# A change to a kernel

A Trainium2 kernel in raw Bass. Each change is traced through the code before it is run; then its result is given, and at the end why.

## The inputs

From the reference program:

~~~python
D_MODEL = 2048
BATCH = 1
SEQ = 256
DEPTH = 1
MLA_HEADS = 8
MLA_Q_RANK = 512
MLA_KV_RANK = 256
MLA_NOPE_DIM = 128
MLA_ROPE_DIM = 64
MLA_V_DIM = 128
MLA_QK_DIM = MLA_NOPE_DIM + MLA_ROPE_DIM
MLA_Q_BLOCK = 128
MOBA_HEADS = 8
MOBA_HEAD_DIM = 128
MOBA_BLOCK = 256
MOBA_TOPK = 3
MOBA_Q_CHUNK = 32
MLA_WIDTH = MLA_HEADS * MLA_V_DIM
MOBA_WIDTH = MOBA_HEADS * MOBA_HEAD_DIM
MIX_WIDTH = MLA_WIDTH + MOBA_WIDTH
IN_SPLITS = (MLA_Q_RANK, MLA_KV_RANK, MLA_ROPE_DIM, MOBA_WIDTH, MOBA_WIDTH, MOBA_WIDTH)
IN_PROJ_DIM = sum(IN_SPLITS)
FFN_DIM = 5632
ROPE_THETA = 10000.0
NORM_EPS = 1e-6
NEG_INF = -1e30
kernel_name = "hymba_mla_moba_macaron_block"
_drawn_inputs = setup_inputs
def setup_inputs(seed: int = 0) -> dict:
    key = jax.random.key(seed)
    ks = jax.random.split(key, 24)
    def w(k, fan_in, fan_out):
        return jax.random.normal(k, (DEPTH, fan_in, fan_out), jnp.float32) * fan_in ** -0.5
    def g(k, n):
        return 1.0 + 0.02 * jax.random.normal(k, (DEPTH, n), jnp.float32)
    return {
        "x": jax.random.normal(ks[0], (BATCH, SEQ, D_MODEL), jnp.float32),
        "ffn1_pre_g": g(ks[1], D_MODEL),
        "ffn1_w_gate": w(ks[2], D_MODEL, FFN_DIM),
        "ffn1_w_up": w(ks[3], D_MODEL, FFN_DIM),
        "ffn1_w_down": w(ks[4], FFN_DIM, D_MODEL),
        "ffn1_post_g": g(ks[5], D_MODEL),
        "mix_pre_g": g(ks[6], D_MODEL),
        "w_in": w(ks[7], D_MODEL, IN_PROJ_DIM),
        "mla_q_norm_g": g(ks[8], MLA_Q_RANK),
        "mla_kv_norm_g": g(ks[9], MLA_KV_RANK),
        "mla_w_uq": w(ks[10], MLA_Q_RANK, MLA_HEADS * MLA_QK_DIM),
        "mla_w_ukv": w(ks[11], MLA_KV_RANK, MLA_HEADS * (MLA_NOPE_DIM + MLA_V_DIM)),
        "mla_out_g": g(ks[12], MLA_WIDTH),
        "moba_out_g": g(ks[13], MOBA_WIDTH),
        "w_out": w(ks[14], MIX_WIDTH, D_MODEL),
        "mix_post_g": g(ks[15], D_MODEL),
        "ffn2_pre_g": g(ks[16], D_MODEL),
        "ffn2_w_gate": w(ks[17], D_MODEL, FFN_DIM),
        "ffn2_w_up": w(ks[18], D_MODEL, FFN_DIM),
        "ffn2_w_down": w(ks[19], FFN_DIM, D_MODEL),
        "ffn2_post_g": g(ks[20], D_MODEL),
    }
def setup_inputs(seed=0):
    import zlib
    import numpy as np
    out = dict(_drawn_inputs(seed))
    spreads = {}
    factors = {'ffn1_pre_g': 3.056,
     'ffn1_post_g': 4.423,
     'mla_q_norm_g': 6.387,
     'mla_kv_norm_g': 4.056,
     'mla_out_g': 22.667,
     'moba_out_g': 21.73,
     'mix_post_g': 10.629,
     'ffn2_pre_g': 19.875,
     'ffn2_post_g': 35.069}
    for name, (base, spread) in spreads.items():
        noise = np.random.default_rng([zlib.crc32(name.encode()), seed]).standard_normal(out[name].shape)
        drawn = base * np.exp(spread * noise) if base else spread * noise
        out[name] = __import__('jax').numpy.asarray(drawn.astype(out[name].dtype))
    for name, factor in factors.items():
        out[name] = (out[name] * factor).astype(out[name].dtype)
    return out
~~~

## The kernel

This version passes the check below. Parts that the changes do not touch are left out, as marked.

~~~python
from collections import namedtuple
from contextlib import ExitStack
import numpy as np
import concourse.bass as bass
from concourse import mybir
P = 128
TILES = 2
TOKENS = P * TILES
D = 2048
DC = D // P
FFN = 5632
FB = 256
N_FB = FFN // FB
FC = FFN // P
HEADS = 8
# ... lines 16 to 19 left out
BANK = 512
# ... lines 21 to 33 left out
IN_BLOCKS, UQ_BLOCKS, UKV_BLOCKS, OUT_BLOCKS = 8, 4, 4, 4
# ... lines 35 to 41 left out
OUT = UKV + UKV_BLOCKS
# ... lines 43 to 48 left out
B_UQ = B_IN + IN_BLOCKS
B_UKV = B_UQ + UQ_BLOCKS
B_OUT = B_UKV + UKV_BLOCKS
# ... lines 52 to 58 left out
T_GU2 = T_UKV + UKV_BLOCKS
# ... lines 60 to 84 left out
O_P3, O_P1, O_P7, O_P6, O_P2, O_P5, O_P4 = range(5, 12)
# ... lines 86 to 88 left out
OP_COUNT = {O_P3: 1, O_P1: 2, O_P7: 3, O_P6: 4, O_P2: 5}
OP_SLOT = {O_P1: 0, O_P3: 1, O_P7: 0, O_P6: 1, O_P5: 0, O_P2: 1, O_P4: 0}
# ... lines 91 to 93 left out
OP_BANK = {O_P1: X_BANK, O_P6: X_BANK, O_P5: X_BANK, O_P3: Y_BANK, O_P2: Y_BANK, O_P7: Z_BANK, O_P4: Z_BANK}
R11, R12, R21, R22 = range(4)
OP_RAW = {O_P1: R11, O_P3: R22, O_P7: R22, O_P6: R11, O_P5: R12, O_P2: R21, O_P4: R21}
def build_layer(nc, x, xT_in, stream, paired, gains, post_gains, rope, out):
    ctx = ExitStack()
    with ctx:
# ... lines 100 to 167 left out
        with ExitStack() as s:
            part0 = sb("part0", [P, TILES, BANK], F32, s)
# ... lines 170 to 179 left out
        rs_rows = part0[:, 0, 0:TOKENS].rearrange("p (t n) -> p t n", t=TILES)
        junk_mix = probs[:, 0, 0:256].bitcast(BF16)
        banks = ctx.enter_context(nc.psum_tensor("banks", [P, 8, BANK], F32))
# ... lines 183 to 195 left out
        piece_used = sem("piece_used")
# ... lines 197 to 205 left out
        taken = sem("taken")
# ... lines 207 to 241 left out
        probs_turned = sem("probs_turned")
# ... lines 243 to 271 left out
        def pair_act(op, a):
            if op in (O_P1, O_P2, O_P4):
                k, t = {O_P1: (0, 0), O_P2: (1, 0), O_P4: (1, 1)}[op]
# ... lines 275 to 296 left out
        def _(sp):
# ... lines 298 to 393 left out
            for n in range(UKV_BLOCKS):
# ... lines 395 to 452 left out
        def _(act):
# ... lines 454 to 456 left out
                    act.wait_ge(piece_used, pc.index - 1)
                nc.scalar.activation(w_hi[:, pc.split, 0:width], raw[:, pc.slot, 0:width], ACT.Copy)\
                  .then_inc(hi_ready, 1)
            def turn_high(turn, k, chunks=range(4)):
                if turn == 0:
                    act.wait_ge(xT_landed[k], 16)
                else:
                    act.wait_ge(quad_turned, 4 * (turn - 1) + k + 1)
                for j in chunks:
                    c = 4 * k + j
                    nc.scalar.activation(act_split(turn, c)[0], turned_chunk(turn, c), ACT.Copy,
                                         scale=gain[:, DC * turn + c:DC * turn + c + 1]).then_inc(act_hi_ready, 1)
            squares = [0]
            def square(of, scratch, tile, col):
                if squares[0]:
                    act.wait_ge(squared, squares[0])
                nc.scalar.activation(scratch, of, ACT.Square, accum_out=sumsq[:, tile, col:col + 1])\
                  .then_inc(squared, 1)
                squares[0] += 1
            def gate(stage, b, parity):
                first, job = (B_GU1, R_PRE1) if stage == GU1 else (B_GU2, R_PRE2)
                if not (isinstance(b, int) and b == 0):
                    act.wait_ge(taken, 2 * first + 2 * b)
                for t in range(TILES):
                    nc.scalar.activation(silu[:, t, :], result(parity, t)[:, 0:FB], ACT.Silu,
                                         scale=rs[:, job, t:t + 1]).then_inc(silu_ready, 1)
            def plain_high(stage, v, k):
                if k == L1 and v.first:
                    free = stage + 7
                elif k == L1:
                    free = used(stage, v.u - 1, L4)
                elif k == L2 and v.first:
                    free = stage + 8
                elif k == L2:
                    free = used(stage, v.u - 1, L5)
                else:
                    free = used(stage, v.u, {L3: L1, L4: L2, L5: L3}[k])
                turn = plain_turn(v, k)
                act.wait_ge(plain_landed[turn], plain_fills(stage, v, k) * 16)
                act.wait_ge(piece_used, free)
                nc.scalar.activation(w_hi[:, turn, :], plain_raw(v, k), ACT.Copy).then_inc(hi_ready, 1)
            def operand_high(stage, v, op):
                if op in (O_P3, O_P1, O_P2):
                    q = OP_RAW[op]
                    act.wait_ge(pair_landed[q], v.u * 16 + 16 * ffn(stage) * (UNITS - 1))
                if op == O_P3 and not v.first:
                    act.wait_ge(piece_used, used(stage, v.u - 1, O_P2))
                elif op == O_P1 and not v.first:
                    act.wait_ge(piece_used, used(stage, v.u - 1, O_P4))
                elif op == O_P7:
                    act.wait_ge(sum_ready, per_unit(stage, v.u, 3, 1))
                    act.wait_ge(op_used, per_unit(stage, v.u, 4, OP_COUNT[O_P1]))
                elif op == O_P6:
                    act.wait_ge(sum_ready, per_unit(stage, v.u, 3, 3))
                    act.wait_ge(op_used, per_unit(stage, v.u, 4, OP_COUNT[O_P3]))
                elif op == O_P5:
                    act.wait_ge(sum_ready, per_unit(stage, v.u, 3, 2))
                    act.wait_ge(op_used, per_unit(stage, v.u, 4, OP_COUNT[O_P7]))
                elif op == O_P2:
                    act.wait_ge(op_used, per_unit(stage, v.u, 4, OP_COUNT[O_P6]))
                elif op == O_P4:
                    act.wait_ge(lo_ready, made(stage, v.u, SUM4))
                    act.wait_ge(piece_used, used(stage, v.u, O_P5))
                nc.scalar.activation(op_hi[:, OP_SLOT[op], :], op_raw(op), ACT.Copy)\
                  .then_inc(hi_ready if op in MADE else op_hi_ready, 1)
            def keep_part(stage, v, to, op):
                if op == O_P1 and not v.first:
                    act.wait_ge(taken, v.u * 4 + 2 * (B_GU1 if stage == GU1 else B_GU2))
                if op in USED:
                    act.wait_ge(piece_used, used(stage, v.u, op))
                else:
                    act.wait_ge(op_used, per_unit(stage, v.u, 4, OP_COUNT[op]))
                nc.scalar.copy(to, banks[:, OP_BANK[op], :]).then_inc(part_kept, 1)
            def gate_mixed(stage, order, part, mixes):
                act.wait_ge(taken, order * 2 + 2 * (B_GU1 if stage == GU1 else B_GU2))
                for t in range(TILES):
                    act.wait_ge(block_mixed, mixes + t)
                    nc.scalar.activation(silu[:, t, :], part[:, t, 0:FB], ACT.Silu).then_inc(silu_ready, 1)
            def unit(stage, v, last=False):
                u = v.u
# ... lines 537 to 545 stand in the diff
                operand_high(stage, v, O_P5)
                keep_part(stage, v, part0[:, 1, :], O_P6)
                operand_high(stage, v, O_P2)
                plain_high(stage, v, L4)
                keep_part(stage, v, part1[:, 0, :], O_P5)
                operand_high(stage, v, O_P4)
                gate_mixed(stage, u * 2, part1, per_unit(stage, u, 4, 1))
                plain_high(stage, v, L5)
                if not last:
                    operand_high(stage, unit_behind(v), O_P3)
                keep_hidden(stage, u * 2 + 1, u * 2)
                if not last:
                    plain_high(stage, unit_behind(v), L1)
                    operand_high(stage, unit_behind(v), O_P1)
            def keep_hidden(stage, b, order):
                first = T_GU1 if stage == GU1 else T_GU2
                act.wait_ge(turned, order + (first + 1))
                nc.scalar.copy(hidT[:, bass.ds(2 * b, 2), :],
                               banks[:, 4, :].rearrange("p (c n) -> p c n", c=2)).then_inc(kept, 1)
            def gate_up(stage, turn):
                if turn == 0:
                    for j in range(4):
                        if j == 0:
                            act.wait_ge(first_landed, 16)
                        elif j == 2:
                            act.wait_ge(raw_landed[0], 16)
                        nc.scalar.activation(w_hi[:, 0, quarter(j)], raw[:, 0, quarter(j)], ACT.Copy)\
                          .then_inc(chunk_hi_ready if j < 3 else hi_ready, 1)
                        if j == 0:
                            act.wait_ge(gains_landed, 16)
                        turn_high(turn, 0, (j,))
                    act.wait_ge(raw_landed[1], 16)
                    for half in range(2):
                        cols = slice(half * PIECE // 2, (half + 1) * PIECE // 2)
                        nc.scalar.activation(w_hi[:, 1, cols], raw[:, 1, cols], ACT.Copy)\
                          .then_inc(hi_ready if half else chunk_hi_ready, 1)
                        if half == 0:
                            turn_high(turn, 1, (0, 1))
                else:
                    turn_high(turn, 0)
                turn_high(turn, 1, range(4) if turn else (2, 3))
                take_high(piece(stage + 2))
                turn_high(turn, 2)
                if turn:
                    take_high(piece(stage + 3))
                turn_high(turn, 3)
                if turn == 0:
                    for t in range(TILES):
                        take_high(piece(stage + 3 + t))
                        act.wait_ge(rows_landed[t], 16)
                        square(rows[:, t, :], junk[:, :], t, 0)
                    take_high(piece(stage + 5))
                else:
                    for t in range(TILES):
                        square(rows[:, t, :], junk[:, :], t, 0)
                    take_high(piece(stage + 4))
                    take_high(piece(stage + 5))
                act.wait_ge(rs_ready, rs_of(R_PRE1 if stage == GU1 else R_PRE2))
                gate(stage, 0, 0)
                take_high(piece(stage + 6))
                take_high(piece(stage + 7))
                keep_hidden(stage, 0, 0)
                act.wait_ge(norm_step, 5 * ffn(stage) + 5)
                act.wait_ge(piece_used, stage + 6)
                nc.scalar.copy(act_hi[:, 0:W_CHUNKS, :].rearrange("p c n -> p (c n)"),
                               normed[:, :, :, :].rearrange("p a o n -> p (a o n)")).then_inc(pair_hi_ready, 1)
                nc.scalar.copy(pair_hi[:, :, :, :], normed_sum[:, :, :, :]).then_inc(pair_hi_ready, 1)
                v = unit_at(0, 0)
                operand_high(stage, v, O_P3)
                operand_high(stage, v, O_P1)
                plain_high(stage, v, L1)
                act.wait_ge(piece_used, stage + 8)
                gate(stage, 1, 1)
                unit(stage, v)
                with act.Fori(0, (UNITS - 3) // 2) as i:
                    unit(stage, unit_at(i, 1))
                    unit(stage, unit_at(i + 1, 0))
                unit(stage, LAST_UNIT, True)
            def take_high_down(pc, n):
                act.wait_ge(raw_landed[pc.slot], 16 * (pc.fills + 1))
# ... lines 626 to 649 left out
            def down(gu_stage, stage):
                take_high_down(piece(stage), 0)
                take_high_down(piece(stage + 1), 1)
                gate_mixed(gu_stage, N_FB - 1, part0, per_unit(gu_stage, UNITS - 1, 4, 3))
# ... lines 654 to 673 left out
            def keep_qk(j):
                act.wait_ge(turned, T_QK + 1 + j)
                for t in range(TILES):
                    ins = nc.scalar.copy(qkT[:, bass.ds(4 * j, 4), tile_of(t)],
                                         banks[:, 4 + t, :].rearrange("p (h n) -> p h n", h=4))
                ins.then_inc(kept, 1)
            def latent_high(first, chunks, bank, g):
                for c in range(chunks):
                    nc.scalar.activation(lat_hi[:, first + c, :],
                                         banks[:, bank + c // 2, (c % 2) * TOKENS:(c % 2 + 1) * TOKENS],
                                         ACT.Copy, scale=gain[:, g + c:g + c + 1]).then_inc(lat_hi_ready, 1)
            def square_latent(tiles_taken, cols, col):
                act.wait_ge(taken, tiles_taken)
                for t in range(TILES):
                    square(lat[:, t, cols], junk_mix[:, 0:cols.stop - cols.start], t, col)
            def keep_q2(j):
                act.wait_ge(turned, T_UQ + j + 1)
                for t in range(TILES):
                    b = banks[:, 4 + t, :].rearrange("p (h n) -> p h n", h=4)
                    nc.scalar.copy(q2T[:, 2 * j:2 * j + 2, tile_of(t)], b[:, 0:2, :])
                    ins = nc.scalar.copy(q2pT[:, j, tile_of(t)], b[:, 2, :])
                ins.then_inc(kept, 1)
            def keep_k2(j):
                act.wait_ge(turned, T_UKV + j + 1)
                for t in range(TILES):
                    b = banks[:, 4 + t, :].rearrange("p (h n) -> p h n", h=4)
                    ins = nc.scalar.copy(k2T[:, 2 * j:2 * j + 2, tile_of(t)], b[:, 0:2, :])
                ins.then_inc(kept, 1)
            def mix_in():
                turn_high(1, 0)
                turn_high(1, 1)
                take_high(piece(IN + 2))
                turn_high(1, 2)
                take_high(piece(IN + 3))
                turn_high(1, 3)
                for t in range(TILES):
                    square(rows[:, t, :], junk[:, :], t, 0)
                take_high(piece(IN + 4), 4 * LAT)
                take_high(piece(IN + 5), 4 * LAT)
                take_high(piece(IN + 6), 4 * LAT)
                take_high(piece(IN + 7), 4 * LAT)
                act.wait_ge(turned, T_CQ + 1)
                latent_high(0, QC, 4, G_Q)
                take_high(piece(IN + 8))
                take_high(piece(IN + 9))
                square_latent(2 * B_IN + 2, slice(0, Q_RANK), 3)
                square_latent(2 * B_IN + 4, slice(Q_RANK, Q_RANK + KV_RANK), 2)
                take_high(piece(IN + 10))
                take_high(piece(IN + 11))
                act.wait_ge(turned, T_CKV + 1)
                latent_high(QC, KVC, 6, G_KV)
                nc.scalar.copy(k2pT[:, :, :], banks[:, 7, :].rearrange("p (v n) -> p v n", v=2)).then_inc(kept, 1)
                with act.Fori(0, 2) as n:
                    for e in range(2):
                        for i in range(4):
                            take_high(piece(IN + 12 + 4 * e + i, n, 8))
                        keep_qk(2 * n + e)
                for i in range(4):
                    take_high(piece(IN + 28 + i))
            def take_high_half(pc, half):
                cols = slice(half * PIECE // 2, (half + 1) * PIECE // 2)
                if half == 0:
                    act.wait_ge(raw_landed[pc.slot], 16 * (pc.fills + 1))
                    act.wait_ge(piece_used, pc.index - 1)
                ins = nc.scalar.activation(w_hi[:, pc.split, cols], raw[:, pc.slot, cols], ACT.Copy)
                if half == 1:
                    ins.then_inc(hi_ready, 1)
            def latent_up():
                uq_width = QC * 2 * (HD + ROPE)
                for j in range(UQ_BLOCKS):
                    take_high(piece(UQ + j), uq_width)
                keep_q2(0)
                take_high(piece(UKV), KVC * BANK)
                keep_q2(1)
                take_high(piece(UKV + 1), KVC * BANK)
                keep_q2(2)
                take_high(piece(UKV + 2), KVC * BANK)
                keep_q2(3)
                take_high(piece(UKV + 3), KVC * BANK)
                keep_k2(0)
# ... lines 754 to 762 stand in the diff
                act.wait_ge(shifted, u + 1)
                if u >= 2:
                    act.wait_ge(probs_turned, u - 1)
                    act.wait_ge(totalled, u - 1)
                nc.scalar.activation(probs[:, a, 0:P], masked[:, a, 0:P], ACT.Exp, bias=shift[:, a, 0:1],
                                     scale=scale, accum_out=total[:, a, 0:1])
                nc.scalar.activation(probs[:, a, P:], masked[:, a, P:], ACT.Exp, bias=shift[:, a, 1:2],
                                     scale=scale, accum_out=total[:, a, 1:2]).then_inc(probs_ready, 1)
            def keep_probs(u):
                a = u % 2
                act.wait_ge(probs_turned, u + 1)
                if u >= 2:
                    act.wait_ge(head_ready, u - 1)
                nc.scalar.copy(probsT[:, a, :], banks[:, 2 + a, 0:3 * P]).then_inc(probs_kept, 1)
            def square_heads(half, t):
                act.wait_ge(head_out, (half + 1) * HEADS)
                square(heads[:, t, half * D // 2:(half + 1) * D // 2], rot_a[:, :].bitcast(BF16), t, half)
            def attention():
                for u in range(2, 2 * HEADS + 2):
                    if u >= 3:
                        keep_probs(u - 2)
                    if u < 2 * HEADS:
                        exponentials(u)
                    if u in (HEADS, HEADS + 1):
                        take_high_half(piece(OUT), u - HEADS)
                    if u in (HEADS + 4, HEADS + 5):
                        take_high_half(piece(OUT + 1), u - HEADS - 4)
                    if u in (HEADS + 2, HEADS + 3):
                        square_heads(0, u - HEADS - 2)
                    if u in (HEADS + 6, HEADS + 7):
                        turn_high(2, 0, ((0, 1), (2, 3))[u - HEADS - 6])
                    if u == HEADS + 9:
                        turn_high(2, 1)
                for t in range(TILES):
                    square_heads(1, t)
            def square_out(n):
                for t in range(TILES):
                    if t == 0:
                        act.wait_ge(tile0_done, FC + n + 1)
                    else:
                        act.wait_ge(piece_used, OUT + 4 * n + 4)
                    square(result(n, t), junk[:, 0:BANK], t, n)
            def mix_out():
                take_high(piece(OUT + 2))
                turn_high(2, 2)
                take_high(piece(OUT + 3))
                turn_high(2, 3)
                for n in range(1, OUT_BLOCKS):
                    take_high(piece(OUT + 4 * n))
                    take_high(piece(OUT + 4 * n + 1))
                    square_out(n - 1)
                    take_high(piece(OUT + 4 * n + 2))
                    take_high(piece(OUT + 4 * n + 3))
                take_high(piece(GU2))
                square_out(OUT_BLOCKS - 1)
                take_high(piece(GU2 + 1))
            act.dma_start(gain[:, :], gains).then_inc(gains_landed, 16)
            gate_up(GU1, 0)
            down(GU1, DOWN1)
            take_high(piece(IN))
            square_down(DOWN1, 1)
            take_high(piece(IN + 1))
            mix_in()
            latent_up()
            attention()
            mix_out()
            gate_up(GU2, 3)
            down(GU2, DOWN2)
            take_high_last(piece(PIECES - 1))
            square_last()
        @block.vector
        def _(dve):
            def take_low(pc, width=PIECE):
                dve.wait_ge(hi_ready, pc.index + 1)
                nc.vector.tensor_tensor(w_lo[:, pc.split, 0:width], raw[:, pc.slot, 0:width],
                                        w_hi[:, pc.split, 0:width], ALU.subtract).then_inc(lo_ready, 1)
            def turn_low(turn, k, chunks=range(4)):
                for j in chunks:
                    c = 4 * k + j
                    if turn == 0 and k == 0:
# ... lines 843 to 848 left out
            def multiply_hidden(stage, b, parity):
# ... lines 850 to 852 left out
                for t in range(TILES):
                    dve.wait_ge(silu_ready, b * 2 + (2 * before + t + 1))
                    nc.vector.scalar_tensor_tensor(
                        out=hid[:, t, :], in0=result(parity, t)[:, FB:], scalar=rs[:, job, t:t + 1],
                        in1=silu[:, t, :], op0=ALU.mult, op1=ALU.mult).then_inc(taken, 1)
# ... lines 858 to 890 left out
            def multiply_mixed(stage, order, part, mixes):
                turns, before = (T_GU1, 0) if stage == GU1 else (T_GU2, N_FB)
                dve.wait_ge(turned, order + turns)
                for t in range(TILES):
                    dve.wait_ge(block_mixed, mixes + t)
                    dve.wait_ge(silu_ready, order * 2 + (2 * before + t + 1))
                    nc.vector.tensor_tensor(hid[:, t, :], part[:, t, FB:], silu[:, t, :], ALU.mult).then_inc(taken, 1)
            def unit(stage, v, last=False):
                u = v.u
                if not v.first:
                    mix_block(stage, u - 1, part0, 0, L5, 4)
                operand_low(stage, v, O_P7)
                if not v.first:
                    multiply_mixed(stage, u * 2 - 1, part0, per_unit(stage, u - 1, 4, 3))
# ... lines 905 to 919 left out
                join_part(part0, 0, banks[:, Y_BANK, :])
# ... lines 921 to 926 left out
                join_part(part0, 1, banks[:, Z_BANK, :])
                if not last:
                    operand_low(stage, unit_behind(v), O_P1)
# ... lines 930 to 1018 left out
            def gate_up(stage):
# ... lines 1020 to 1031 left out
                operand_low(stage, v, O_P1)
# ... lines 1033 to 1054 left out
            def down(gu_stage, stage, sums_before, gain_loads):
                base = DOWN1 if stage == DOWN1 else DOWN2 - FC
                take_low_down(piece(stage), 0, base)
                mix_block(gu_stage, UNITS - 1, part0, 0, L5, 4)
                take_low_down(piece(stage + 1), 1, base)
                multiply_mixed(gu_stage, N_FB - 1, part0, per_unit(gu_stage, UNITS - 1, 4, 3))
# ... lines 1061 to 1098 left out
            def rotate_qk(j, parity):
                dve.wait_ge(piece_used, j * 4 + (IN + 4 * 3))
                dve.wait_ge(turned, T_QK + j)
                for t in range(TILES):
                    if t == 1:
                        dve.wait_ge(taken, j * 2 + (2 * (B_IN + 2) + 1))
# ... lines 1105 to 1107 left out
                    rotate_done(a, b, to, j * 2 + (2 + t + 1)).then_inc(taken, 1)
            def scale_latent(b, width, at):
                dve.wait_ge(piece_used, IN + 4 * (b + 1))
                for t in range(TILES):
                    nc.vector.tensor_scalar(lat[:, t, at:at + width], result(b, t)[:, 0:width],
                                            rs[:, R_PRE_MIX, t:t + 1], None, ALU.mult).then_inc(taken, 1)
# ... lines 1114 to 1122 left out
            def scale_v1(n, parity):
                dve.wait_ge(piece_used, IN + 4 * (7 + n))
                for t in range(TILES):
                    nc.vector.tensor_scalar(v1[:, t, quarter(n)], result(parity, t),
                                            rs[:, R_PRE_MIX, t:t + 1], None, ALU.mult).then_inc(taken, 1)
            def mix_in():
# ... lines 1129 to 1139 left out
                dve.wait_ge(taken, 2 * B_IN + 4)
# ... lines 1141 to 1169 left out
            def split_q2(j):
                dve.wait_ge(piece_used, UQ + j + 1)
                dve.wait_ge(turned, T_UQ + j)
                for t in range(TILES):
                    if t == 1:
                        dve.wait_ge(taken, 2 * (B_UQ + j) + 1)
# ... lines 1176 to 1181 left out
                    rotate_done(a, b, to, 10 + 2 * j + t + 1).then_inc(taken, 1)
            def split_kv2(j):
                dve.wait_ge(turned, T_UKV + j)
                dve.wait_ge(piece_used, UKV + j + 1)
                for t in range(TILES):
# ... lines 1187 to 1189 left out
                    nc.vector.tensor_scalar(v2[:, t, 2 * j * HD:(2 * j + 2) * HD].rearrange("p (h n) -> p h n", h=2),
                                            of[:, :, HD:], rs[:, R_KV, t:t + 1], None, ALU.mult).then_inc(taken, 1)
# ... lines 1192 to 1336 left out
        def _(pe):
# ... lines 1338 to 1356 left out
            def dense_piece(pc, i, blk, parity, width=BANK, n_turn=None):
# ... lines 1358 to 1360 left out
                if i == 0 and not (isinstance(blk, int) and blk in (B_GU1, B_GU1 + 1)):
                    pe.wait_ge(taken, blk * 2 - 2)
# ... lines 1363 to 1392 left out
            def plain_product(stage, v, k):
# ... lines 1394 to 1396 left out
                if k == L1 and v.first:
                    pe.wait_ge(taken, 2 * blocks + 4)
# ... lines 1399 to 1412 left out
            def product(stage, v, op):
# ... lines 1414 to 1422 left out
                elif op == O_P1 and not v.first:
# ... lines 1424 to 1435 left out
                fresh = op in (O_P1, O_P3, O_P2, O_P7)
# ... lines 1437 to 1442 left out
            def unit(stage, v):
                product(stage, v, O_P3)
                product(stage, v, O_P1)
# ... lines 1446 to 1463 left out
            def turn_hidden(stage, b):
# ... lines 1465 to 1467 left out
                pe.wait_ge(taken, b * 2 + (2 * blocks + 2))
# ... lines 1469 to 1549 left out
            def turn_latent(first, chunks, bank, col, count):
                pe.wait_ge(taken, count)
                for c in range(chunks):
                    for t in range(TILES):
                        mm = nc.tensor.transpose(banks[:, bank + c // 2, (c % 2) * TOKENS + t * P:
                                                       (c % 2) * TOKENS + (t + 1) * P],
                                                 lat[:, t, col + c * P:col + (c + 1) * P], ident[:, :])
                return mm
            def turn_qk(j):
                pe.wait_ge(taken, j * 2 + (2 * (B_IN + 2) + 2))
                pe.wait_ge(kept, K_QK + j)
                for t in range(TILES):
                    for h in range(4):
                        mm = nc.tensor.transpose(banks[:, 4 + t, tile_of(h)], turn_in[:, t, tile_of(h)], ident[:, :])
                mm.then_inc(turned, 1)
            def mix_in():
                first_block(IN, B_IN, 1)
                for i in range(4):
                    dense_piece(piece(IN + 4 + i), i, B_IN + 1, 1, LAT)
                    if i == 1:
                        pe.wait_ge(act_ready, 2 * DC)
                        turn_latent(0, QC, 4, 0, 2 * B_IN + 2).then_inc(turned, 1)
                for i in range(4):
                    dense_piece(piece(IN + 8 + i), i, B_IN + 2, 0)
                    if i == 1:
                        turn_latent(QC, KVC, 6, Q_RANK, 2 * B_IN + 4)
                        pe.wait_ge(pe_rows, 2)
                        for v in range(2):
                            for t in range(TILES):
                                at = v * TOKENS + t * P
                                mm = nc.tensor.transpose(banks[:, 7, at:at + P],
                                                         turn_in[:, t, v * ROPE:v * ROPE + P], ident[:, :])
                        mm.then_inc(turned, 1)
                pe.wait_ge(lat_ready, QC)
                with pe.Fori(0, 2) as n:
                    for e in range(2):
                        for i in range(4):
                            dense_piece(piece(IN + 12 + 4 * e + i, n, 8), i, n * 2 + (B_IN + 3 + e), 1 - e)
                            if i == 1:
                                turn_qk(2 * n + e)
                for i in range(4):
                    dense_piece(piece(IN + 28 + i), i, B_IN + 7, 1)
            def latent_block(pc, blk, first, chunks, rhs, width):
                pe.wait_ge(lo_ready, pc.index + 1)
                pe.wait_ge(taken, 2 * blk - 2)
                rhs_hi, rhs_lo = rhs
                for c in range(chunks):
                    for t in range(TILES):
                        mm = three_passes(result(blk, t)[:, 0:width], lat_hi[:, first + c, tile_of(t)],
                                          lat_lo[:, first + c, tile_of(t)], rhs_hi[:, c, :], rhs_lo[:, c, :],
                                          start=(c == 0), stop=(c == chunks - 1))
                return mm
            def turn_q2(j):
                pe.wait_ge(taken, 2 * (B_UQ + j) + 2)
                pe.wait_ge(kept, K_UQ + j)
                for t in range(TILES):
                    for h in range(3):
                        mm = nc.tensor.transpose(banks[:, 4 + t, tile_of(h)], turn_in[:, t, tile_of(h)], ident[:, :])
                mm.then_inc(turned, 1)
            def turn_k2(j):
                pe.wait_ge(taken, 2 * (B_UKV + j) + 2)
                pe.wait_ge(kept, K_UKV + j)
                for t in range(TILES):
                    for h in range(2):
                        mm = nc.tensor.transpose(banks[:, 4 + t, tile_of(h)], turn_in[:, t, tile_of(h)], ident[:, :])
                mm.then_inc(turned, 1)
            def latent_up():
                width = 2 * (HD + ROPE)
                for j in range(UQ_BLOCKS):
                    pc = piece(UQ + j)
                    rhs = [cut(w, pc.split, QC, width) for w in (w_hi, w_lo)]
                    latent_block(pc, B_UQ + j, 0, QC, rhs, width).then_inc(piece_used, 1)
                    if j >= 1:
                        turn_q2(j - 1)
                for j in range(UKV_BLOCKS):
                    pc = piece(UKV + j)
                    rhs = [cut(w, pc.split, KVC, BANK) for w in (w_hi, w_lo)]
                    latent_block(pc, B_UKV + j, QC, KVC, rhs, BANK).then_inc(piece_used, 1)
                    if j == 0:
                        turn_q2(UQ_BLOCKS - 1)
                    else:
                        turn_k2(j - 1)
# ... lines 1632 to 1639 stand in the diff
                    pe.wait_ge(peaked, u - 1)
                h = u % HEADS
                for t, at in ((0, slice(0, P)), (1, slice(P, 3 * P))):
                    keys = slice(0, (t + 1) * P)
                    if u < HEADS:
                        mm = nc.tensor.matmul(s[:, at], qkT[:, h, tile_of(t)], qkT[:, HEADS + h, keys],
                                              start=True, stop=True)
                    else:
                        nc.tensor.matmul(s[:, at], q2T[:, h, tile_of(t)], k2T[:, h, keys], start=True, stop=False)
                        mm = nc.tensor.matmul(s[:, at], q2pT[:, h // 2, tile_of(t)], k2pT[:, h % 2, keys],
                                              start=False, stop=True)
                mm.then_inc(scores_ready, 1)
            def turn_probs(u):
                a = u % 2
                pe.wait_ge(probs_ready, u + 1)
                if u >= 2:
                    pe.wait_ge(probs_kept, u - 1)
                for n in range(3):
                    mm = nc.tensor.transpose(banks[:, 2 + a, tile_of(n)], probs[:, a, tile_of(n)], ident[:, :])
                mm.then_inc(probs_turned, 1)
            def weigh_values(u):
                a, h = u % 2, u % HEADS
                values = v1 if u < HEADS else v2
                cols = slice(h * HD, (h + 1) * HD)
                pe.wait_ge(probs_kept, u + 1)
                if u >= 2:
                    pe.wait_ge(head_out, u - 1)
                nc.tensor.matmul(banks[:, 4 + a, 0:P], probsT[:, a, 0:P], values[:, 0, cols], start=True, stop=True)
                nc.tensor.matmul(banks[:, 4 + a, P:2 * P], probsT[:, a, P:2 * P], values[:, 0, cols],
                                 start=True, stop=False)
                nc.tensor.matmul(banks[:, 4 + a, P:2 * P], probsT[:, a, 2 * P:], values[:, 1, cols],
# ... lines 1671 to 1677 stand in the diff
                    if u < 2 * HEADS + 2:
                        turn_probs(u - 2)
                    weigh_values(u - 3)
                    if u == HEADS + 5:
                        turn(2, 0)
                    if u == HEADS + 8:
                        turn(2, 1)
            def out_piece(pc, i, n, n_turn=None):
                pe.wait_ge(lo_ready, pc.index + 1)
                rhs_hi, rhs_lo = cut(w_hi, pc.split, 4, BANK), cut(w_lo, pc.split, 4, BANK)
                def chunk(j, t):
                    c = 4 * i + j
                    hi, lo = act_split(2, c)
                    return three_passes(result(n, t), hi[:, tile_of(t)], lo[:, tile_of(t)],
                                        rhs_hi[:, j, :], rhs_lo[:, j, :], start=(c == 0), stop=(c == DC - 1))
                if i < 3:
                    for j in range(4):
                        if n_turn is not None:
                            pe.wait_ge(act_ready, DC * n_turn + 4 * i + j + 1)
                        for t in range(TILES):
                            mm = chunk(j, t)
                    mm.then_inc(piece_used, 1)
                else:
                    if n_turn is not None:
                        pe.wait_ge(act_ready, DC * (n_turn + 1))
                    for t in range(TILES):
                        for j in range(4):
                            mm = chunk(j, t)
                        mm.then_inc(piece_used if t else tile0_done, 1)
            def mix_out():
                pe.wait_ge(act_ready, 2 * DC + 4)
                out_piece(piece(OUT), 0, 0)
                turn(2, 2)
                out_piece(piece(OUT + 1), 1, 0, 2)
                turn(2, 3)
                for i in range(2, 4):
                    out_piece(piece(OUT + i), i, 0, 2)
                for n in range(1, OUT_BLOCKS):
                    for i in range(4):
                        if i == 0 and n >= 2:
                            pe.wait_ge(squared, 16 + 2 * (n - 1))
                            pe.wait_ge(y_scaled, 4 + 2 * (n - 1))
                        out_piece(piece(OUT + 4 * n + i), i, n)
            pe.wait_ge(mask_cleared, 1)
            for _ in range(WARM):
                nc.tensor.matmul(banks[:, 5, 0:P], mask[:, 0:P], mask[:, 0:P], start=True, stop=True)
            pe.wait_ge(consts_made, 1)
            gate_up(GU1, 0)
            down(GU1, DOWN1)
            mix_in()
            latent_up()
            attention()
            mix_out()
            gate_up(GU2, 3)
            down(GU2, DOWN2)
def rope_tables():
    parts = []
    for dim in (HD, ROPE):
        inv = (np.float32(1.0) / (np.float32(10000.0) ** (np.arange(0, dim, 2, dtype=np.float32) / np.float32(dim))))
        ang = np.arange(TOKENS, dtype=np.float32)[:, None] * inv.astype(np.float32)[None, :]
        parts += [np.cos(ang), -np.sin(ang), np.sin(ang)]
    return np.concatenate(parts, axis=1).astype(np.float32)
def lay_out_weights(w):
    stream = np.zeros((PIECES, P, PIECE), np.float32)
    paired = np.zeros((8 * (UNITS - 1), P, OPERAND), np.float32)
    def put(first, a):
        groups, cols, chunks, _, width = a.shape
        a = a.transpose(1, 0, 3, 2, 4).reshape(cols * groups, P, chunks * width)
        stream[first:first + cols * groups, :, 0:chunks * width] = a
    def cut_up(m, chunks, width):
        rows, cols = m.shape
        return m.reshape(rows // (chunks * P), chunks, P, cols // width, width).transpose(0, 3, 1, 2, 4)
    for n, gu, dn in ((1, GU1, DOWN1), (2, GU2, DOWN2)):
        gate, up = (cut_up(w[f"ffn{n}_w_{k}"][0], 4, FB) for k in ("gate", "up"))
        both = np.concatenate([gate, up], axis=4)
        put(gu, both[:, 0:2])
        put(dn, cut_up(w[f"ffn{n}_w_down"][0], 2, D // 2))
        blocks = both.transpose(1, 0, 2, 3, 4).reshape(N_FB, DC, P, BANK)
        def side_by_side(parts):
            return np.concatenate(parts, axis=1)
# ... lines 1758 to 1799 left out
~~~

## The check

Each version is built for the chip and then run in the instruction-level simulator with its race detector on. The run must end, and the outputs must be finite and agree with the reference within bounds. A version can fail by a data race, a semaphore race, a deadlock, NaN or inf, wrong values, a read of memory that it has not written, or a refusal by the build. The simulator fills memory that was never written with NaN and refuses most reads of bytes that still belong to an earlier tile.

## Change 1, to the kernel above

~~~diff
--- before.py
+++ after.py
@@ -537,9 +537,9 @@
                 operand_high(stage, v, O_P7)
                 if not v.first:
                     gate_mixed(stage, u * 2 - 1, part0, per_unit(stage, u - 1, 4, 3))
-                keep_part(stage, v, part0[:, 0, :], O_P1)
                 operand_high(stage, v, O_P6)
                 plain_high(stage, v, L2)
+                keep_part(stage, v, part0[:, 0, :], O_P1)
                 plain_high(stage, v, L3)
                 keep_hidden(stage, 1 if v.first else u * 2 - 2, u * 2 - 1)
                 keep_part(stage, v, part1[:, 1, :], O_P7)
@@ -754,9 +754,9 @@
                 keep_k2(1)
                 exponentials(0)
                 keep_k2(2)
-                keep_k2(3)
                 keep_probs(0)
                 exponentials(1)
+                keep_k2(3)
             def exponentials(u):
                 a = u % 2
                 scale = MOBA_SCALE if u < HEADS else MLA_SCALE
@@ -1632,8 +1632,9 @@
                     if j >= 2:
                         scores(j - 2)
                 scores(2)
+                pe.wait_ge(taken, 2 * (B_UKV + UKV_BLOCKS) - 1)
+                turn_probs(0)
                 turn_k2(UKV_BLOCKS - 1)
-                turn_probs(0)
             def scores(u):
                 s = banks[:, 6 + u % 2, :]
                 if u >= 2:
@@ -1671,7 +1672,7 @@
                                  start=False, stop=True).then_inc(head_ready, 1)
             def attention():
                 for u in range(3, 2 * HEADS + 3):
-                    if u == HEADS:
+                    if u == 3:
                         pe.wait_ge(kept, K_GU2)
                     if u < 2 * HEADS:
                         scores(u)
~~~

### Trace

1. The diff, in order.
- ACT `unit`: `keep_part(stage, v, part0[:, 0, :], O_P1)` moves behind `operand_high(O_P6)` and `plain_high(L2)`. It touches X_BANK, part0, `part_kept`, `hi_ready`.
- ACT `latent_up`: `keep_k2(3)` moves behind `keep_probs(0)` and `exponentials(1)`. It touches banks 4/5, bank 2, probs, probsT, `kept`, `probs_kept`.
- PE `latent_up`: adds `pe.wait_ge(taken, 2 * (B_UKV + UKV_BLOCKS) - 1)`; `turn_probs(0)` now precedes `turn_k2(3)`.
- PE `attention`: the wait for `kept, K_GU2` moves from u == 8 to u == 3.

2. Hunk 1, deadlock. `operand_high(O_P6)` waits for `sum_ready` 3 of the unit and for `op_used` 1 (P3). `operand_high(O_P7)` before it already waited for `op_used` 2. L2 waits for `stage + 8` in the first unit and for `used(u - 1, L5)` later. For the first unit, `stage + 8` was already awaited ahead of `gate(stage, 1, 1)`; for a middle and the last unit it belongs to the earlier unit. Could DVE need `part_kept` before making sum 3? Its `join_part(part0, 0, banks[:, Y_BANK, :])` stands behind left-out lines 905 to 919, and where the sums fall is not printed. No printed cycle exists.

3. Hunk 1, counts. `op_hi_ready` still gets P7, P6 and `hi_ready` L2, L3, each in that order, and P1's is still the unit's first `part_kept`. The guard on part0[:, 0], `taken >= 4u + ...`, travels with the call. L3 still follows it.

4. Hunk 1, bank X. P6 uses P1's bank and is absent from `fresh = op in (O_P1, O_P3, O_P2, O_P7)`, so it adds onto P1's sum. Formerly P6's high half was issued behind the copy of P1. Could PE have relied on that instead of `part_kept`? The deciding lines of `product`, 1414 to 1435, are left out. A comparable pair is printed: `operand_high(O_P5)` is issued before `keep_part(..., O_P6)`, and P5 accumulates into the same bank. There the operand chain cannot protect the copy, so some explicit wait must guard P5. Whether P6 has one too is not printed; this stays the main risk.

5. Hunk 3, bank 2. `turn_probs(0)` writes bank 2. Formerly `turn_k2(3)` had waited for taken 2·B_UKV + 8. Now the count is 2·B_UKV + 7, tile 0 of the last block. `mix_in` pairs B_IN + 1 with parity 1, and B_UKV = B_IN + 12, so block B_UKV + 3 has odd parity. If results lie at 2·parity + tile, bank 2 is tile 0, released at exactly +7; tile 1 is bank 3. If they lie at parity + 2·tile, bank 2 belongs to the previous block, also released. Within `split_kv2`, `taken` sits on the last read of each tile. DVE reading bank 3 beside PE writing bank 2 is no collision by the Trainium skill's PSUM page, which makes different banks safe.

6. Bank 3 is written by `turn_probs(1)` at u = 3, behind `turn_k2(3)`, which waits for +8. Closed.

7. Order of the turns. PE: `turn_k2(2)`, scores(1), scores(2), taken +7, `turn_probs(0)` needing `probs_ready` 1, then `turn_k2(3)` needing taken +8 and kept K_UKV + 3. ACT: exponentials(0), keep_k2(2), keep_probs(0) on `probs_turned` 1, exponentials(1) on `shifted` 2, keep_k2(3) on turned T_UKV + 4. ACT's waits for `turned` and `probs_turned` are met by earlier PE work, and scores(1) precedes the added `taken` wait there. DVE's printed `split_kv2(3)` needs T_UKV + 3, already supplied. The DVE shift lines are left out, but no printed dependency returns to `keep_k2(3)`.

8. Banks 4/5. `weigh_values(0)` writes bank 4 after `probs_kept` 1, which no longer implies that `keep_k2(3)` has read it. Is that a race? PE reaches it at u = 3, behind the moved `kept, K_GU2`. No attention copy increments `kept`, so this value means all four k2 copies. Closed, and the scores at u = 8 are covered as well.

9. The new u = 3 wait can be met: `keep_k2(3)` needs only `turn_k2(3)` and exponentials(1), both ahead of it. For middle u and u = 18 nothing changes. probs[:, 0] was already live before the move; probs[:, 1] and probsT have no printed alias with `turn_in`.

10. Weighing: the attention changes carry exact replacement waits. The riskiest access is P6 accumulating into X_BANK beside the delayed P1 copy; the P5/P6 pattern suggests explicit `part_kept` guards, though P6's is unseen. The forecast is a pass, with a data race there as the alternative.

Verdict before the run: it passes the check (chance of passing: 73 in 100).

### Result

The version passed the check. It also gave the right result on a Trainium2 chip.

## Why change 1 passed

A near version failed with a data race:

~~~text
PsumBankConflict: PSUM bank conflict (core 0): DVE READ(banks) and the earlier PE WRITE(banks) both use PSUM bank 2, partitions 0-31, and nothing orders them: the earlier instruction is PE instruction #4225 and engine DVE is only synchronized with PE instructions through #4218.
Prior Instruction I-7494 :  PE Matmult out=[dt.float32@banks_set+1280:[[4096, 128], [1, 128]]] in=[dt.float32@ident_set:[[128, 128], [1, 128]], dt.float32@probs_set+256:[[768, 128], [1, 128]]] start_tensor_calc=True stop_tensor_calc=True is_transpose=True tile_size=(128, 128) tile_position=(0, 0)  update:S[probs_turned]++1
[cut]
~~~

From that version to this one:

~~~diff
--- before.py
+++ after.py
@@ -1633,4 +1633,5 @@
                         scores(j - 2)
                 scores(2)
+                pe.wait_ge(taken, 2 * (B_UKV + UKV_BLOCKS) - 1)
                 turn_probs(0)
                 turn_k2(UKV_BLOCKS - 1)
~~~

The easiest place to break is PSUM bank 2. `turn_probs(0)` writes `banks[:, 2 + a, tile_of(n)]` with a = 0, while the last `split_kv2` may still be reading its product there.

Formerly `turn_k2(UKV_BLOCKS - 1)` ran first on PE, and its wait for `taken` at 2·B_UKV + 8 covered both tiles. With the turns swapped that cover is gone. The added `pe.wait_ge(taken, 2 * (B_UKV + UKV_BLOCKS) - 1)` asks for 2·B_UKV + 7, the increment on the last read of tile 0. Tile 1 is then likely in bank 3, first rewritten by `turn_probs(1)`, behind `turn_k2(3)`.

The near version lacks exactly this line. Its message names a PE transpose at banks+1280, which is bank 2, column 256, from probs+256: the third transpose of `turn_probs(0)`. The DVE read is likely tile 0 in `split_kv2(3)`; the message does not print that instruction. The deciding rule, no unordered accesses by two engines to one bank and quadrant, comes from the message and agrees with the Trainium skill's PSUM page.

For banks 4 and 5, `kept, K_GU2` at u == 3 stands before `weigh_values(0)`. The guard between P1's copy and P6 is in left-out lines; the pass shows it sufficient in the simulator.

The trace in hindsight. The forecast was right. Step 5 decided it: the new wait equals 2·B_UKV + 7, block B_UKV + 3 has odd parity, and the near version's conflict on bank 2 confirms the hazard that this count closes. 

Steps 2 and 4 rested on left-out lines of DVE `unit` and PE `product`; step 4 inferred the guard from the P5/P6 pattern. Step 5 left the bank layout open between two cases, and the message's bank 2 fits its first. Step 7 lacked the DVE shift lines, and step 8 took the value of `K_GU2` from its use. The pass settles these doubts for the simulator, and the chip run gave the right result.

To carry over. When two PE operations that write different PSUM banks are swapped, check which reads the first one's wait also covered for the other's bank, and recount whether a new wait reaches the increment on the last read of that bank.
